# A change to a kernel

A Trainium2 kernel in Tile. Each change is traced through the code before it is run; then its result is given, and at the end why.

## The inputs

From the reference program:

~~~python
D_MODEL = 2048
BATCH = 1
SEQ = 512
DEPTH = 1
DEC_BATCH = 1
DEC_SEQ = 64
PAST_LEN = 1024
CHUNK = 64
N_META = 16
EPS = 1e-6
GLA_HEADS = 4
GLA_DK = D_MODEL // 16
GLA_DV = D_MODEL // 8
GLA_RANK = 16
GLA_TAU = 16.0
GLA_BLOCK = CHUNK
SB_HEAD_DIM = 128
SB_HEADS = D_MODEL // 256
SB_Q_BLOCK = 128
GLA_QK = GLA_HEADS * GLA_DK
GLA_V = GLA_HEADS * GLA_DV
SB_W = SB_HEADS * SB_HEAD_DIM
IN_SIZES = (GLA_QK, GLA_QK, GLA_V, GLA_V, GLA_RANK, SB_W, SB_W, SB_W, SB_W, D_MODEL, D_MODEL)
IN_SPLITS = tuple(int(s) for s in np.cumsum(IN_SIZES)[:-1])
IN_COLS = int(sum(IN_SIZES))
kernel_name = "gla_stickbreak_hybrid_stream_step"
_first_inputs = setup_inputs
_narrow_inputs = setup_inputs
_drawn_inputs = setup_inputs
def setup_inputs(seed: int = 0) -> dict:
    key = jax.random.key(seed)
    ks = jax.random.split(key, 16)
    f32 = jnp.float32
    nrm = lambda k, shape, scale: jax.random.normal(k, shape, f32) * scale
    return {
        "x_prompt": nrm(ks[0], (BATCH, SEQ, D_MODEL), 1.0),
        "x_sample": nrm(ks[1], (DEC_BATCH, DEC_SEQ, D_MODEL), 1.0),
        "cache_sb_k": nrm(ks[2], (DEPTH, DEC_BATCH, PAST_LEN, SB_HEADS, SB_HEAD_DIM), 1.0),
        "cache_sb_v": nrm(ks[3], (DEPTH, DEC_BATCH, PAST_LEN, SB_HEADS, SB_HEAD_DIM), 1.0),
        "state_gla": nrm(ks[4], (DEPTH, DEC_BATCH, GLA_HEADS, GLA_DK, GLA_DV), 1.0),
        "meta_tokens": nrm(ks[5], (N_META, D_MODEL), 1.0),
        "pre_gain": 1.0 + nrm(ks[6], (DEPTH, D_MODEL), 0.01),
        "w_in": nrm(ks[7], (DEPTH, D_MODEL, IN_COLS), D_MODEL ** -0.5),
        "w_a2": nrm(ks[8], (DEPTH, GLA_RANK, GLA_QK), GLA_RANK ** -0.5),
        "b_a": nrm(ks[9], (DEPTH, GLA_QK), 0.01),
        "gla_gain": 1.0 + nrm(ks[10], (DEPTH, GLA_HEADS, GLA_DV), 0.01),
        "w_up_gla": nrm(ks[11], (DEPTH, GLA_V, D_MODEL), GLA_V ** -0.5),
        "w_up_sb": nrm(ks[12], (DEPTH, SB_W, D_MODEL), SB_W ** -0.5),
        "w_o": nrm(ks[13], (DEPTH, D_MODEL, D_MODEL), D_MODEL ** -0.5),
        "post_gain": 1.0 + nrm(ks[14], (DEPTH, D_MODEL), 0.01),
    }
def setup_inputs(seed=0):
    import zlib
    import numpy as np
    out = dict(_first_inputs(seed))
    spreads = {}
    factors = {}
    for name, (base, spread) in spreads.items():
        noise = np.random.default_rng([zlib.crc32(name.encode()), seed]).standard_normal(out[name].shape)
        drawn = base * np.exp(spread * noise) if base else spread * noise
        out[name] = __import__('jax').numpy.asarray(drawn.astype(out[name].dtype))
    for name, factor in factors.items():
        out[name] = (out[name] * factor).astype(out[name].dtype)
    return out
def setup_inputs(seed=0):
    out = dict(_narrow_inputs(seed))
    wider = {'pre_gain': 4.35, 'b_a': 12.0, 'gla_gain': 11.1, 'post_gain': 8.85}
    for name, times in wider.items():
        mean = out[name].mean()
        out[name] = (mean + times * (out[name] - mean)).astype(out[name].dtype)
    return out
def setup_inputs(seed=0):
    import zlib
    import numpy as np
    out = dict(_drawn_inputs(seed))
    spreads = {}
    factors = {}
    for name, (base, spread) in spreads.items():
        noise = np.random.default_rng([zlib.crc32(name.encode()), seed]).standard_normal(out[name].shape)
        drawn = base * np.exp(spread * noise) if base else spread * noise
        out[name] = __import__('jax').numpy.asarray(drawn.astype(out[name].dtype))
    for name, factor in factors.items():
        out[name] = (out[name] * factor).astype(out[name].dtype)
    return out
~~~

## The kernel

This version passes the check below. Parts that the changes do not touch are left out, as marked.

~~~python
from contextlib import ExitStack
import numpy as np
import concourse.bass as bass
import concourse.tile as tile
from concourse import mybir
from concourse._compat import with_exitstack
F32 = mybir.dt.float32
F32R = mybir.dt.float32r
BF16 = mybir.dt.bfloat16
I32 = mybir.dt.int32
AF = mybir.ActivationFunctionType
ALU = mybir.AluOpType
PSUM = bass.MemoryType.PSUM
P = 128
D = 2048
SEQ, META, DEC, PAST = 512, 16, 64, 1024
TP = META + SEQ
T = TP + DEC
TO = T - META
GH, DK, DV = 4, 128, 256
SH, SD = 8, 128
KT = D // P
EPS = 1e-6
# ... lines 24 to 28 left out
HW = T // 2
GC = 640
def constants():
    i = np.arange(P)
    ident = np.eye(P)
# ... lines 34 to 36 left out
    for h in LEVELS:
        t = np.array([b * 2 * h + h + j for b in range(P // (2 * h)) for j in range(h)])
        ok = (i[:, None] // (2 * h) == t[None, :] // (2 * h)) & (i[:, None] % (2 * h) < h)
        lev.append(ok.astype(float))
    lev.append(np.eye(P))
    reset = np.ones(GC)
    reset[[0, 128, 256, 384, 512, 576]] = 0.0
    reset = np.broadcast_to(reset, (P, GC))
    return np.ascontiguousarray(np.concatenate([ident, tri, neg] + lev + [reset], axis=1).astype(np.float32))
BLK = 7
# ... lines 47 to 56 stand in the diff
            n *= x
        if eng == "pe":
            if name == "transpose":
                return 0.11
            dt = ins[0].dtype
            return max(0.215, n * 1.67e-3) if dt == F32 else max(0.11, n * 0.42e-3)
        if eng == "act":
# ... lines 64 to 67 left out
    def note(self, eng, name, args, kw):
        aps = [x for x in list(args) + list(kw.values()) if isinstance(x, bass.AP)]
        out = kw["out"] if "out" in kw else args[0]
        ins = [x for x in aps if x is not out]
        names = [x.tensor.name for x in ins]
        if "dma" in name:
# ... lines 74 to 84 stand in the diff
        start = self.free.get(eng, 0.0)
        for x in names + [out.tensor.name]:
            start = max(start, self.ready.get(x, 0.0) + (0.0 if eng == "pe" and x == out.tensor.name else 0.1))
        end = start + self.cost(eng, name, out, ins)
# ... lines 89 to 95 stand in the diff
            {"gen": gen, "ready": self.last, "cond": None, "eng": None, "wait": False, "slack": slack, "lead": lead}
        )
    def due(self, e):
        return max(e["ready"] + e["slack"], self.free.get(e["eng"], 0.0)) - e["lead"]
    def run(self):
        while self.streams:
            able = []
            for e in self.streams:
                if e["cond"] and not e["cond"]():
                    e["wait"] = True
                    continue
                if e["wait"]:
                    e["ready"], e["wait"] = max(e["ready"], self.last), False
# ... lines 109 to 115 stand in the diff
                e["cond"], e["eng"] = x
                e["ready"], e["wait"] = self.last, False
            except StopIteration:
# ... lines 119 to 121 left out
        self.plan, self.key, self.engine = plan, key, engine
# ... lines 123 to 133 left out
def hybrid_step_kernel(ctx: ExitStack, tc: tile.TileContext, a, o):
    nc = tc.nc
    plan = Plan()
    sync, act, dve, pool, pe = (
        Engine(plan, key, e)
        for key, e in (("sp", nc.sync), ("act", nc.scalar), ("dve", nc.vector), ("pool", nc.gpsimd), ("pe", nc.tensor))
    )
    class Region:
        def __init__(self, name, side="left", space=None):
            kw = {"side": side} if space is None else {"side": side, "space": space}
            self.guard = tc.tile_pool(name=name, bufs=1, reuse_waits="tile", **kw)
            self.pool = self.guard.__enter__()
            self.held = {}
        def tile(self, shape, dtype, name, tag=None, bufs=1):
            x = self.pool.tile(shape, dtype, name=name, tag=tag or name, bufs=bufs)
# ... lines 149 to 155 stand in the diff
    ms = tc.manual_schedule()
    ms.__enter__()
    act.preload_act_table_set("natural_log_exp_and_others")
    cst = Region("cst")
    ident = cst.tile([P, P], F32, "ident")
    sync.dma_start(out=ident, in_=a["consts"][:, 0:P])
    one = cst.tile([P, 1], F32, "one")
    dve.memset(one, 1.0)
    rawp = Region("rawp")
    pools = {}
    class Banks:
# ... lines 167 to 171 left out
        def take(self, box, key):
            i = min(self.idle, key=lambda x: self.when[x])
            self.idle.remove(i)
            box[key] = self.region.tile([P, 512], F32, f"b{i}")
            box[key, "i"] = i
            plan.ready[box[key].tensor.name] = self.when[i]
        def get(self, box, key):
            yield (lambda: self.quota > 0), "pe"
            self.quota -= 1
            self.take(box, key)
        def spare(self):
            return len(self.idle) - self.quota
        def put(self, box, key):
            i = box[key, "i"]
            self.idle.append(i)
            self.when[i] = plan.last
# ... lines 188 to 190 left out
    banks = Banks(8, 4)
    scratch = {}
    def dram(key, cols, rows=P):
        scratch[key] = tc.dram_tile([rows, cols], F32, name="d_" + "_".join(map(str, key)))
        return scratch[key]
    def load(out, src):
        sync.dma_start(out=out, in_=src)
        plan.last = max(plan.last, plan.ready[out.tensor.name])
    loads, units, preps, split_at = [], [], [], []
    state = {"load": 0, "prep": 0, "loads": 0, "hi": 0, "conv": 0, "pe": 0}
    queue, slower = [], []
    def next_load():
        if state["load"] < state["loads"]:
            loads[state["load"]]()
            state["load"] += 1
    def after(eng, f, line=queue):
        line.append((plan.last, eng, f))
    def raw_tile():
        return rawp.tile([P, 8, 2 * P], F32, "raw", bufs=3)
    def add_load(box, key, src, c0, k0):
        def f():
            box[key] = raw_tile()
            sync.dma_start(
                out=box[key],
                in_=src[k0 * P : (k0 + 8) * P, c0 : c0 + 2 * P].rearrange("(k p) c -> p k c", p=P),
            )
        loads.append(f)
    def convert():
        while state["hi"] < len(units):
            i = state["hi"]
            u = units[i]
            yield lambda: i < state["pe"] + 4 and state["prep"] >= u["prep"] and u["loaded"]()
            src = u["src"]()
            plan.last = max(plan.last, plan.ready[src.tensor.name])
            yield "act"
            u["hi"] = pools["ring"].tile([P, 4, P], F32R, "whi", bufs=4)
            u["lo"] = pools["ring"].tile([P, 4, P], F32R, "wlo", bufs=4)
            act.copy(u["hi"], src)
            state["hi"] += 1
    def remain():
        while state["conv"] < len(units):
            yield lambda: state["hi"] > state["conv"]
            u = units[state["conv"]]
            plan.last = plan.ready[u["hi"].tensor.name]
            yield "dve"
            dve.tensor_sub(u["lo"], u["src"](), u["hi"].bitcast(F32))
            split_at.append(plan.last)
            if u["post"]:
                u["post"]()
            state["conv"] += 1
    def combine():
        while state["prep"] < len(preps):
            when, u, f = preps[state["prep"]]
            yield lambda: when() and state["conv"] >= u
            t = max(plan.ready[x.tensor.name] for x in f(None))
            plan.last = max(t, split_at[u - 1] if u else 0.0)
            yield "pool"
            plan.free["pool"] = max(plan.free.get("pool", 0.0), plan.last)
            f(pool)
            state["prep"] += 1
    def multiply():
        while state["pe"] < len(units):
            u = units[state["pe"]]
            yield (lambda: state["conv"] > state["pe"] and banks.spare() >= u["banks"] and u["need"]()), "pe"
            u["mm"](u["hi"], u["lo"])
            state["pe"] += 1
    def follow(line):
        while True:
# ... lines 259 to 265 stand in the diff
    def passes(bank, hi, lo, xhi, xlo, first, last):
        for n, (w, x) in enumerate(((hi, xhi), (hi, xlo), (lo, xhi))):
            pe.matmul(bank, w, x, start=first and n == 0, stop=last and n == 2, skip_group_check=True)
    def strassen(src, c0, kh, blocks, n, put, need=None, hooks={}):
        box = {}
# ... lines 271 to 279 left out
        u0, p0, kq = len(units), len(preps), kh // 4
        def loaded(x="b"):
# ... lines 282 to 295 left out
        for name, blk in PRODUCTS:
            for q in range(kh // 4):
                def get(name=name, q=q):
                    return source(name)[:, q * 4 : q * 4 + 4]
                def mm(hi, lo, name=name, blk=blk, q=q):
                    if q == 0 and name not in ONTO:
                        banks.take(box, name)
                    if q == 0 and name in hooks:
                        hooks[name]()
                    bank = box[ONTO.get(name, name)][:, :n]
                    for k in range(4):
                        xhi, xlo = blocks(blk, q * 4 + k)
                        passes(
                            bank, hi[:, k], lo[:, k], xhi, xlo,
                            q == 0 and k == 0 and name not in ONTO, q == kh // 4 - 1 and k == 3,
                        )
                    if q == kh // 4 - 1:
                        done(name, bank)
                def ready(name=name, blk=blk):
                    first = {"W12": "W11", "S4": "S2"}.get(name)
                    return (first is None or (first, "out") in box) and (need is None or need(blk))
                last = q == kh // 4 - 1
                post = next_load if last and (name == "S4" or (name == "S2" and kh == 8)) else None
# ... lines 319 to 323 left out
                box[key] = pools["ev"].tile([P, HW], F32, key)[:, :n]
# ... lines 325 to 348 left out
    hp = Region("hp")
# ... lines 350 to 352 left out
    for blk in range(BLK):
# ... lines 354 to 356 left out
    def in_pair(c0, keys, kind):
        wide = kind == "wide"
        n, x0 = (HW, 0) if wide else (TO // 2, 8)
        outs = {}
        def put(ct, half, f, last):
            if ct not in outs:
                outs[ct] = pools["ev"].tile([P, T], F32, "out", bufs=3)
            t = outs[ct]
            if wide:
                pieces = ((8 * half, 0, 8), (META + 288 * half, 8, HW))
            else:
                pieces = ((288 * half, 0, 288),)
            for d, s0, s1 in pieces:
                f(t[:, d : d + s1 - s0], slice(s0, s1))
            if last:
                done(ct)
        def done(ct):
            cols = T if wide else TO
            t = outs.pop(ct)[:, :cols]
            d = dram(keys[ct], cols)
            def store():
                sync.dma_start(out=d, in_=t)
                saved.add(keys[ct])
            if kind == "silu":
                for c in range(0, TO, TO // 2):
                    silu(t[:, c : c + TO // 2], store if c else None)
            elif kind == "query":
                after("act", lambda: (act.mul(t, t, SD**-0.5), store()))
            else:
                store()
        def silu(x, then):
            e = []
            def size():
                e.append(pools["ev"].tile([P, TO // 2], F32, "e"))
                dve.scalar_tensor_tensor(e[0], x, -1.0, x, op0=ALU.mult, op1=ALU.min)
            def mul():
                pool.tensor_mul(x, x, e[0])
                if then:
                    then()
# ... lines 396 to 407 left out
        before = list(pairs[-2:])
        pairs.append(keys)
        def need(blk):
# ... lines 411 to 432 left out
    def rsqrt(r, v, t):
        act.activation(r, v, AF.Ln)
        act.activation(r, r, AF.Exp, scale=-0.5)
        dve.tensor_mul(t, r, r)
# ... lines 437 to 443 stand in the diff
        ((0, 128, xp[120:248]),),
        ((0, 40, xp[248:288]), (64, 40, xs_[24:64])),
# ... lines 446 to 460 stand in the diff
    next_load()
# ... lines 462 to 483 stand in the diff
    banks.take(box, "gr1")
    banks.take(box, "gr2")
    gr1, gr2 = box["gr1"], box["gr2"]
    def put(k, blk, src):
        hi, lo = (x[:, k] for x in h[blk])
        act.copy(hi, src)
        dve.tensor_sub(lo, src, hi.bitcast(F32))
    def sums(k, x11, x12, x21, x22, t2):
        for blk, src in ((T1, x11), (T2, t2), (T3, x12), (T4, x21)):
            put(k, blk, src)
        for kt, bank, blk in ((k, gr1, H11), (k + 8, gr1, H21), (k, gr2, H11), (k, gr2, T1), (k + 8, gr2, H22)):
# ... lines 495 to 499 left out
    for k in range(8):
        base = st.tile([P, 4, HW], F32, "base", bufs=2)
        x11, x21, x22, x12 = (base[:, i] for i in range(4))
        for kt, first, second in ((k, x11, x12), (k + 8, x21, x22)):
            banks.take(box, "t1")
# ... lines 505 to 516 stand in the diff
            banks.put(box, "t1")
            banks.put(box, "t2")
        for blk, src in ((H11, x11), (H21, x21), (H22, x22)):
            put(k, blk, src)
        t2 = st.tile([P, HW], F32, "t2", bufs=2)
        pool.tensor_sub(x11, x12, x11)
# ... lines 523 to 533 left out
    grs = pools["ev"].tile([P, T], F32, "out", bufs=3)[:16]
# ... lines 535 to 537 left out
    banks.put(box, "gr1")
    banks.put(box, "gr2")
    d_gr = dram(("gr",), T, 16)
    sync.dma_start(out=d_gr, in_=grs)
    made = set()
    opnd = {}
# ... lines 544 to 549 stand in the diff
            f(outs[ct][:, half * halves : half * halves + halves], slice(0, halves))
            if last:
                done(2 * p + ct, outs.pop(ct), got[ct])
# ... lines 553 to 570 stand in the diff
        def f():
            dve.tensor_mul(t, t, s)
            sync.dma_start(out=d, in_=t)
            made.update(((x, c) for x in ("gated", "stored")))
        after("dve", f, slower)
    m_tiles = {}
    def m_part(c, x, t0, n):
        at = (2 * (c % 2) + x) * TO + t0
        return m_tiles[c // 2][:, at : at + n]
    def done_sb(c, t, s):
        s, yg = s
        def f():
            dve.tensor_mul(t, t, s)
            after("pool", g, slower)
        def g():
            pool.tensor_add(t, t, yg)
            made.add(("gated", KT + c))
            after("act", hi, slower)
        def hi():
            if c // 2 not in m_tiles:
                m_tiles[c // 2] = block(M_TAGS[c // 2])
            act.copy(m_part(c, 0, 0, TO), t)
            after("dve", lo, slower)
        def lo():
# ... lines 595 to 601 stand in the diff
    for p in range(8):
        up_pair(a["w_up_gla"][0], p, "og", done_gla)
    n_gla = len(units)
# ... lines 605 to 655 stand in the diff
        gr = r.tile([16, T], F32, "gr")
        reset = r.tile([P, GC], F32, "reset")
        sync.dma_start(out=wa2, in_=a["w_a2"][0])
        sync.dma_start(out=reset, in_=a["consts"][:, 3 * P + 512 : 3 * P + 512 + GC])
        load(gr, d_gr)
        yield
        box = {}
        for hh in range(GH):
# ... lines 664 to 690 left out
        st = gst[hh]
# ... lines 692 to 701 left out
        act.activation(x, x, AF.Exp, scale=sc16)
# ... lines 703 to 707 left out
        plan.last = max(plan.last, plan.free["pool"])
        box = {}
# ... lines 710 to 718 left out
        sc = st["sc"][:, :w].rearrange("p (c b s h) -> p c b s h", c=n, s=2, h=h)[:, :, :, 1, :]
# ... lines 720 to 731 left out
        st = gst[hh]
        k, q, sc = st["k"], st["q"], st["sc"]
        box = {}
# ... lines 735 to 748 left out
        for hh in range(GH):
# ... lines 750 to 756 left out
        box = {}
# ... lines 758 to 768 left out
    def tokens(t, src, skip=0):
# ... lines 770 to 775 left out
        st = gst[hh] = {}
# ... lines 777 to 783 left out
    def gla_head(hh):
        r = bg["r"]
        if hh not in gst:
            yield lambda: ("gq", hh) in saved and ("gk", hh) in saved
            gla_fetch(hh)
        st = gst[hh]
        k, cs, q = st["k"], st["cs"], st["q"]
        plan.last = max(plan.last, st["at"])
        sc = st["sc"] = r.tile([P, GC], F32, "sc")
# ... lines 793 to 801 left out
        act.activation(ec, cs, AF.Exp, scale=sc16)
        for lo, hi, n in ((0, 512, 128), (512, GC, 64)):
# ... lines 804 to 808 left out
        end = r.tile([P, 6], F32, "end")
        act.activation(kd, kd, AF.Exp, scale=sc16)
# ... lines 811 to 816 left out
        plan.last = t
        qe = q
# ... lines 819 to 823 left out
        at = plan.last
        plan.last = t
        yield from turned(kd, CHUNKS, kn, "act")
        st["v1"] = r.tile([P, GC], F32, "x1")
        st["vn1"] = r.tile([P, 5, P], F32, "v1")
        tokens(st["v1"], scratch["gv", 2 * hh + 1])
        plan.last = max(t, at)
        yield
        gdone.add(("v1", hh))
# ... lines 833 to 841 stand in the diff
                yield from turned(v0, CHUNKS, vn, "dve")
            else:
                vn = st["vn1"]
                yield lambda: ("vn1", hh) in gdone
            def rows(c):
                return (slice(0, P), c) if c < 4 else (slice(64 * (c - 4), 64 * (c - 3)), 4)
# ... lines 848 to 860 left out
            yield from banks.get(box, "c")
            ob, b2, b3 = box["o"], box["b"], box["c"]
            pe.matmul(b3[:, :P], kn[rows(5)], vn[rows(5)], start=True, stop=True)
            for c in range(6):
                nt = P if c < 4 else META if c == 4 else 64
                lo = c * P if c < 5 else 576
# ... lines 867 to 873 stand in the diff
            act.copy(ot[:, : 512 - META], ob[:, META:])
# ... lines 875 to 889 stand in the diff
        if all((x, hh + 1) in saved for x in ("gk", "gq")):
            gla_fetch(hh + 1)
        plan.last = t
        sq = [r.tile([P, GC], F32, "v1")[:, :TO], q[:, :TO]]
        yield "act"
        act.activation(sq[0], o_t[0][:, :TO], AF.Square)
# ... lines 896 to 906 left out
        rs, v = sq
        act.activation(rs, v, AF.Ln)
        yield "act"
        act.activation(rs, rs, AF.Exp, scale=-0.5)
# ... lines 911 to 915 left out
        dve.scalar_tensor_tensor(rs, v, 1.5, rs, op0=ALU.add, op1=ALU.mult)
# ... lines 917 to 920 left out
        plan.last = max(plan.last, at)
# ... lines 922 to 930 left out
    ORDER = "DEABC"
# ... lines 932 to 995 left out
        box = {}
# ... lines 997 to 1019 left out
        st = sst[i]
# ... lines 1021 to 1024 left out
        def mm(at, n, w, x, stop=True):
            pe.matmul(z[:, at : at + n], w, x, start=fresh[0], stop=stop, skip_group_check=True)
            fresh[0] = False
# ... lines 1028 to 1048 left out
        def add(x, c0, n, y, d0):
            pool.tensor_add(L[x][:, c0 : c0 + n], L[x][:, c0 : c0 + n], L[y][:, d0 : d0 + n])
# ... lines 1051 to 1063 left out
        st = sst[i]
# ... lines 1065 to 1083 left out
        st = sst[i]
        w = st["w" + which]
        vn = st["vn"] if which in "ABC" else None
        first = [which == "A"]
        def mm(out, at, n, v, x):
            pe.matmul(out[:, at : at + n], v, x, start=first[0], stop=False, skip_group_check=True)
            first[0] = False
# ... lines 1091 to 1103 left out
    def sb_chain(i, which):
        r = bg["r"]
        n = SPANS[which]
        at = ORDER.index(which)
# ... lines 1108 to 1113 left out
        st = sst[i]
# ... lines 1115 to 1122 left out
        act.activation(t, t, AF.Exp, scale=-1.0)
# ... lines 1124 to 1129 left out
        hi = r.tile([P, 512], F32R, "h")[:, :n]
        lo = r.tile([P, 512], F32R, f"t{seq % 2}")[:, :n]
# ... lines 1132 to 1153 left out
        if which == "E":
            yield "act"
            st["os"] = r.tile([P, DEC], F32, "os")
# ... lines 1157 to 1163 left out
            dve.tensor_mul(y[:, SEQ:], st["os"], y[:, SEQ:])
# ... lines 1165 to 1169 left out
    def split(key, blk, src, tags):
        tag = tags[blk]
        free = n_in - 14 + LAST_USE[tag[:2]] if key == "og" else n_in
        yield (lambda: state["pe"] >= free), "act"
        t = block(tag)
        hi, lo = opnd[key, blk] = [t[:, x * 1152 : (x + 1) * 1152].rearrange("p (k t) -> p k t", k=4) for x in range(2)]
        act.copy(hi, src)
        yield "dve"
        dve.tensor_sub(lo, src, hi.bitcast(F32))
        if key == "og":
# ... lines 1180 to 1205 stand in the diff
        bg["lmask"] = r.tile([P, 512], F32, "lmask")
        bg["ones"] = r.tile([P, P], F32, "ones")
        pool.memset(bg["ones"], 1.0)
        load(bg["lmask"], a["consts"][:, 3 * P : 3 * P + 512])
        yield
        plan.add(gla_side(), SLACK)
        for hh in range(GH):
# ... lines 1213 to 1219 left out
        c2 = r.tile([P, 512], F32, "t0")[:, : 2 * P].rearrange("p (a b) -> p a b", a=2)
# ... lines 1221 to 1225 left out
        dve.tensor_copy(bg["ident_b"], ident)
        for g in (sb_small(), sb_pre(), sb_past(), sb_chains(0), sb_chains(1)):
            plan.add(g, SLACK)
# ... lines 1229 to 1314 stand in the diff
    "cache_sb_v": (1, 1, PAST, SH, SD), "state_gla": (1, 1, GH, DK, DV), "meta_tokens": (META, D),
    "pre_gain": (1, D), "w_in": (1, D, 11280), "w_a2": (1, 16, 512), "b_a": (1, 512), "gla_gain": (1, GH, DV),
    "w_up_gla": (1, 1024, D), "w_up_sb": (1, 1024, D), "w_o": (1, D, D), "post_gain": (1, D),
}
_OUTS = {
    "y_p": (1, SEQ, D), "y_s": (1, DEC, D), "k_p": (1, 1, TP, SH, SD), "v_p": (1, 1, TP, SH, SD),
    "gla_p": (1, 1, GH, DK, DV), "k_s": (1, 1, DEC, SH, SD), "v_s": (1, 1, DEC, SH, SD), "gla_s": (1, 1, GH, DK, DV),
}
def kernel(**inputs):
# ... lines 1324 to 1326 left out
    arrays, ins, outs = {}, {}, {}
# ... lines 1328 to 1330 left out
    for name, arr in arrays.items():
        ins[name[3:]] = nc.dram_tensor(name, arr.shape, mybir.dt.from_np(arr.dtype), kind="ExternalInput").ap()
    for name, shape in _OUTS.items():
        outs[name] = nc.dram_tensor(f"out_{name}", shape, F32, kind="ExternalOutput").ap()
# ... lines 1335 to 1338 left out
~~~

## The check

Each version is built for the chip and then run in the instruction-level simulator with its race detector on. The run must end, and the outputs must be finite and agree with the reference within bounds. A version can fail by a data race, a semaphore race, a deadlock, NaN or inf, wrong values, a read of memory that it has not written, or a refusal by the build. The simulator fills memory that was never written with NaN and refuses most reads of bytes that still belong to an earlier tile. Tile gives a tile its slot at its first write; tiles of one tag take their slots in the order in which the code first writes them, while other ready work may be reordered; a deadlock over slots is found when the kernel is built.

## Change 1, to the kernel above

~~~diff
--- before.py
+++ after.py
@@ -47,10 +47,11 @@
 H11, H21, H22, T1, T2, T3, T4 = range(7)
 PRODUCTS = (("W11", H11), ("W22", T4), ("S3", T3), ("S1", T1), ("S2", T2), ("W12", H21), ("S4", H22))
 ONTO = {"W12": "W11", "S4": "S1"}
-SLACK = 0.2
+SLACK = 0.5
 class Plan:
     def __init__(self):
         self.free, self.ready, self.used, self.last, self.streams = {}, {}, {}, 0.0, []
+        self.base, self.now = {}, 0.0
     def cost(self, eng, name, out, ins):
         n = 1
         for x in out.shape[1:]:
@@ -74,11 +75,11 @@
             size = 4.0
             for x in out.shape:
                 size *= x
-            start = max([self.last, self.free.get(eng, 0.0)] + [self.ready.get(x, 0.0) for x in names + [out.tensor.name]])
+            start = max([self.now, self.free.get(eng, 0.0)] + [self.ready.get(x, 0.0) for x in names] + [self.base.get(out.tensor.name, 0.0)])
             self.free[eng] = start + 0.5
             self.free["dma"] = max(self.free.get("dma", 0.0), start + 1.9) + size / 350e3
             end = self.free["dma"] + 1.8
-            self.ready[out.tensor.name] = end
+            self.ready[out.tensor.name] = max(self.ready.get(out.tensor.name, 0.0), end)
             for x in names:
                 self.used[x] = max(self.used.get(x, 0.0), end)
             return
@@ -89,7 +90,7 @@
         self.free[eng] = end
         for x in names + [out.tensor.name]:
             self.used[x] = max(self.used.get(x, 0.0), end)
-        self.ready[out.tensor.name] = end
+        self.ready[out.tensor.name] = self.base[out.tensor.name] = end
         self.last = end
     def add(self, gen, slack=0.0, lead=0.0):
         self.streams.append(
@@ -109,7 +110,7 @@
                 able.append(e)
             assert able, "streams wait for each other"
             e = min(able, key=self.due)
-            self.last = e["ready"]
+            self.last = self.now = e["ready"]
             try:
                 x = next(e["gen"])
                 x = x if isinstance(x, tuple) else (x, None) if callable(x) else (None, x)
@@ -149,7 +150,7 @@
             held = self.held.setdefault(tag or name, [])
             held.append(x.tensor.name)
             if len(held) > bufs:
-                plan.ready[held[-1]] = plan.used.get(held[-1 - bufs], 0.0) + 0.1
+                plan.ready[held[-1]] = plan.base[held[-1]] = plan.used.get(held[-1 - bufs], 0.0) + 0.1
             return x
         def close(self):
             self.guard.__exit__(None, None, None)
@@ -259,7 +260,7 @@
             yield lambda: bool(line) or state["pe"] == len(units)
             if not line:
                 return
-            t, eng, f = line.pop(0)
+            t, eng, f = line.pop(0 if line is queue else min(range(len(line)), key=lambda i: line[i][0]))
             plan.last = t
             yield eng
             f()
@@ -437,7 +438,7 @@
         dve.scalar_tensor_tensor(t, t, -0.5, v, op0=ALU.mult, op1=ALU.mult)
         dve.scalar_tensor_tensor(r, t, 1.5, r, op0=ALU.add, op1=ALU.mult)
     st = Region("st", "right")
-    xt = st.tile([P, 5, D], F32, "xt")
+    xt = [st.tile([P, D], F32, f"xt{i}") for i in range(5)]
     xp, xs_ = a["x_prompt"][0], a["x_sample"][0]
     parts = (
         ((0, 8, a["meta_tokens"][0:8]), (8, 120, xp[0:120])),
@@ -446,15 +447,20 @@
         ((0, 8, a["meta_tokens"][8:16]), (8, 120, xp[288:408])),
         ((0, 104, xp[408:512]), (104, 24, xs_[0:24])),
     )
-    pool.memset(xt[32:64, 2], 0.0)
+    pool.memset(xt[2][32:64], 0.0)
+    pool.memset(xt[2][96:128], 0.0)
     for i in range(5):
         for r0, n, src in parts[i]:
-            (sync if i % 2 == 0 else act).dma_start(out=xt[r0 : r0 + n, i], in_=src)
+            (sync if i % 2 == 0 else act).dma_start(out=xt[i][r0 : r0 + n], in_=src)
     wgr = raw_tile().rearrange("p a b -> p (a b)")[:, : KT * 16].rearrange("p (k c) -> p k c", c=16)
     sync.dma_start(out=wgr, in_=a["w_in"][0][:, C_GR : C_GR + 16].rearrange("(k p) c -> p k c", p=P))
     gainT = cst.tile([P, KT], F32, "gainT")
+    ggain = cst.tile([P, GH, 2], F32, "ggain")
+    nba = cst.tile([P, GH], F32, "nba")
     with nc.allow_non_contiguous_dma(reason="small"):
         act.dma_start(out=gainT, in_=a["pre_gain"][0].rearrange("(k p) -> p k", p=P))
+        sync.dma_start(out=nba, in_=a["b_a"][0].rearrange("(h p) -> p h", p=P))
+        sync.dma_start(out=ggain, in_=a["gla_gain"][0].rearrange("h (j p) -> p h j", p=P))
     gr_w = rawp.tile([P, 8, 2 * P], F32R, "raw", bufs=3).rearrange("p a b -> p (a b)")
     gr_hi = gr_w[:, : KT * 16].rearrange("p (k c) -> p k c", c=16)
     gr_lo = gr_w[:, KT * 16 : 2 * KT * 16].rearrange("p (k c) -> p k c", c=16)
@@ -462,22 +468,32 @@
     box = {}
     ss = cst.tile([P, 5, 4], F32, "ss")
     sv = cst.tile([P, 3, 5], F32, "sv")
-    for i in (1, 0, 3, 2, 4):
-        r = slice(0, P if i != 2 else 104)
+    def squares(i, split):
         for j in range(4):
-            x = xt[r, i, j * 512 : (j + 1) * 512]
+            x = xt[i][:, j * 512 : (j + 1) * 512]
             banks.take(box, "j")
-            if j < 3:
-                act.activation(box["j"][r], x, AF.Square, accum_out=ss[r, i, j : j + 1])
+            if j < split:
+                act.activation(box["j"], x, AF.Square, accum_out=ss[:, i, j : j + 1])
             else:
-                dve.tensor_mul(box["j"][r], x, x)
-                dve.reduce_sum(ss[r, i, j : j + 1], box["j"][r], axis=mybir.AxisListType.X)
+                dve.tensor_mul(box["j"], x, x)
+                dve.reduce_sum(ss[:, i, j : j + 1], box["j"], axis=mybir.AxisListType.X)
             banks.put(box, "j")
-        v, t, rs = (sv[r, j, i : i + 1] for j in range(3))
-        dve.reduce_sum(v, ss[r, i], axis=mybir.AxisListType.X)
+    def scale(i, n):
+        v, t, rs = (sv[:, j, i : i + n] for j in range(3))
+        dve.reduce_sum(v, ss[:, i : i + n], axis=mybir.AxisListType.X)
         dve.tensor_scalar(v, v, 1.0 / D, EPS, op0=ALU.mult, op1=ALU.add)
         rsqrt(rs, v, t)
-        dve.tensor_scalar(xt[r, i], xt[r, i], rs, None, op0=ALU.mult)
+        for x in range(n):
+            dve.tensor_scalar(xt[i + x], xt[i + x], rs[:, x : x + 1], None, op0=ALU.mult)
+    squares(1, 4)
+    squares(0, 4)
+    squares(3, 4)
+    scale(0, 2)
+    squares(2, 4)
+    squares(4, 3)
+    scale(2, 2)
+    scale(4, 1)
+    dve.tensor_scalar(nba, nba, -1.0, None, op0=ALU.mult)
     act.copy(gr_hi, wgr)
     dve.tensor_sub(gr_lo, wgr, gr_hi.bitcast(F32))
     next_load()
@@ -505,12 +521,12 @@
             banks.take(box, "t2")
             b1, b2 = box["t1"], box["t2"]
             c = slice(kt * P, (kt + 1) * P)
-            pe.transpose(b1[:, 0:128], xt[:, 0, c], ident)
-            pe.transpose(b1[:, 128:256], xt[:, 1, c], ident)
-            pe.transpose(b1[:, 256:296], xt[0:40, 2, c], ident[0:40, 0:40])
-            pe.transpose(b2[:, 0:128], xt[:, 3, c], ident)
-            pe.transpose(b2[:, 128:256], xt[:, 4, c], ident)
-            pe.transpose(b2[:, 256:296], xt[64:104, 2, c], ident[64:104, 64:104])
+            pe.transpose(b1[:, 0:128], xt[0][:, c], ident)
+            pe.transpose(b1[:, 128:256], xt[1][:, c], ident)
+            pe.transpose(b1[:, 256:296], xt[2][0:40, c], ident[0:40, 0:40])
+            pe.transpose(b2[:, 0:128], xt[3][:, c], ident)
+            pe.transpose(b2[:, 128:256], xt[4][:, c], ident)
+            pe.transpose(b2[:, 256:296], xt[2][64:104, c], ident[64:104, 64:104])
             g = gainT[:, kt : kt + 1]
             act.mul(first, b1[:, :HW], g)
             dve.tensor_scalar(second, b2[:, :HW], g, None, op0=ALU.mult)
@@ -544,6 +560,7 @@
     halves = TO // 2
     def up_pair(src, p, key, done):
         outs, got = {}, {}
+        depth = 2 if key == "og" else 4
         def put(ct, half, f, last):
             if ct not in outs:
                 outs[ct] = pools["ev"].tile([P, T], F32, "out", bufs=3)[:, :TO]
@@ -553,18 +570,21 @@
         def blocks(blk, k):
             return [x[:, k] for x in opnd[key, blk]]
         def fetch(ct):
-            got[ct] = pools["gate"].tile([P, TO], F32, "gate", bufs=2)
+            got[ct] = pools[key].tile([P, TO], F32, "gate", bufs=depth)
             sync.dma_start(out=got[ct], in_=scratch["mg" if key == "og" else "ms", 2 * p + ct])
             t = plan.ready[got[ct].tensor.name]
             slower.append((t, "act", lambda x=got[ct]: act.activation(x, x, AF.Sigmoid)))
             if key == "os":
-                yg = pools["yg"].tile([P, TO], F32, "yg", bufs=2)
+                yg = pools[key].tile([P, TO], F32, "yg", bufs=depth)
                 sync.dma_start(out=yg, in_=scratch["yg", 2 * p + ct])
                 got[ct] = got[ct], yg
         def need(blk):
-            x, c = {H11: ("gated", -1), T1: ("gated", -2), T4: ("stored", -4), H21: ("stored", -1)}.get(blk, ("", -3 * KT))
+            x, c = {
+                H11: ("gated", 1 - depth), T1: ("gated", -depth), T4: ("stored", -4), H21: ("stored", -1)
+            }.get(blk, ("", -3 * KT))
+            first = KT if key == "os" and x == "gated" else 0
             c += 2 * p + (KT if key == "os" else 0)
-            return (key, blk) in made and (c < 0 or (x, c) in made)
+            return (key, blk) in made and (c < first or (x, c) in made)
         strassen(src, 2 * p * P, 4, blocks, halves, put, need, {"W11": lambda: fetch(1), "S1": lambda: fetch(0)})
     def done_gla(c, t, s):
         d = dram(("yg", c), TO)
@@ -595,7 +615,7 @@
             dve.tensor_sub(m_part(c, 1, 0, TO), t, m_part(c, 0, 0, TO).bitcast(F32))
             made.update((("m", c), ("stored", KT + c)))
         after("dve", f, slower)
-    OG_TAGS = {H11: "h0h", H22: "h0l", T2: "h6h", T3: "h6l", T1: "h5h", H21: "h5l", T4: "h3h"}
+    OG_TAGS = {H11: "h0h", H21: "h0l", T4: "h6h", T3: "h6l", T1: "h5h", T2: "h5l", H22: "h3h"}
     OS_TAGS = {H11: "h3l", H22: "h4h", T2: "h4l", T3: "h1h", T1: "h1l", H21: "h2h", T4: "h2l"}
     M_TAGS = list(OG_TAGS.values()) + [OS_TAGS[H11]]
     LAST_USE = {f"h{blk}": 2 * i + 2 for i, (_, blk) in enumerate(PRODUCTS)}
@@ -605,51 +625,46 @@
     for p in range(8):
         up_pair(a["w_up_sb"][0], p, "os", done_sb)
     n_up = len(units)
-    def wo_pair(p, evac):
+    wo = {}
+    PARTS = ((0, 256), (256, TO - 256))
+    def wo_pair(p, groups):
         box = {}
         add_load(box, "a", a["w_o"][0], 2 * p * P, 0)
         add_load(box, "b", a["w_o"][0], 2 * p * P, 8)
-        for ct in range(2):
-            for kh in range(2):
-                for q in range(2):
-                    def get(ct=ct, kh=kh, q=q):
-                        return box["ab"[kh]][:, q * 4 : q * 4 + 4, ct * P : (ct + 1) * P]
-                    def mm(hi, lo, ct=ct, kh=kh, q=q):
-                        if kh == 0 and q == 0:
-                            banks.take(box, 0)
-                            banks.take(box, 1)
+        for parts in groups:
+            for ct in range(2):
+                for kq in range(4):
+                    def get(ct=ct, kq=kq):
+                        return box["ab"[kq // 2]][:, kq % 2 * 4 : kq % 2 * 4 + 4, ct * P : (ct + 1) * P]
+                    def mm(hi, lo, ct=ct, kq=kq, parts=parts):
+                        if kq == 0:
+                            for s in parts:
+                                banks.take(box, s)
                         for k in range(4):
-                            kt = kh * 8 + q * 4 + k
-                            for s in range(2):
+                            kt = kq * 4 + k
+                            for s in parts:
+                                t0, n = PARTS[s]
                                 passes(
-                                    box[s][:, :halves], hi[:, k], lo[:, k],
-                                    m_part(kt, 0, s * halves, halves), m_part(kt, 1, s * halves, halves),
+                                    box[s][:, :n], hi[:, k], lo[:, k], m_part(kt, 0, t0, n), m_part(kt, 1, t0, n),
                                     kt == 0, kt == KT - 1,
                                 )
-                        if kh == 1 and q == 1:
-                            evac(2 * p + ct, box)
+                        if kq == 3:
+                            wo["evac"](2 * p + ct, dict(box), parts)
                     units.append(
                         {
-                            "src": get, "mm": mm, "post": next_load if ct == 1 and q == 1 else None, "prep": 0,
-                            "banks": 2 if kh == 0 and q == 0 else 0,
-                            "loaded": lambda kh=kh: "ab"[kh] in box,
-                            "need": lambda kh=kh, q=q: all(("m", kh * 8 + q * 4 + k) in made for k in range(4)),
+                            "src": get, "mm": mm, "prep": 0, "banks": len(parts) if kq == 0 else 0,
+                            "post": next_load if parts == groups[-1] and ct == 1 and kq % 2 else None,
+                            "loaded": lambda kq=kq: "ab"[kq // 2] in box,
+                            "need": lambda kq=kq: all(("m", kq * 4 + k) in made for k in range(4)),
                         }
                     )
-    wo = {}
     for p in range(8):
-        wo_pair(p, lambda c, box: wo["evac"](c, dict(box)))
+        wo_pair(p, ((0, 1),) if p < 7 else ((1,), (0,)))
     state["loads"] = len(loads)
     bg = {}
     gdone = set()
     gst = {}
     sc16 = -1.0 / 16.0
-    ggain = cst.tile([P, GH, 2], F32, "ggain")
-    nba = cst.tile([P, GH], F32, "nba")
-    with nc.allow_non_contiguous_dma(reason="small"):
-        sync.dma_start(out=nba, in_=a["b_a"][0].rearrange("(h p) -> p h", p=P))
-        sync.dma_start(out=ggain, in_=a["gla_gain"][0].rearrange("h (j p) -> p h j", p=P))
-    dve.tensor_scalar(nba, nba, -1.0, None, op0=ALU.mult)
     def decays():
         r = Region("bgd", "right")
         wa2 = r.tile([16, 512], F32, "wa2")
@@ -833,9 +848,10 @@
         o_t = []
         box = {}
         for j in range(2):
-            s = r.tile([P, 6, P], F32, "s")
+            s = r.tile([P, 5, P], F32, "s")
+            s5 = r.tile([P, P], F32, "s5")
             t = plan.last
-            load(s[:, 5], a["state_gla"][0, 0, hh][:, j * P : (j + 1) * P])
+            load(s5, a["state_gla"][0, 0, hh][:, j * P : (j + 1) * P])
             plan.last = t
             if j == 0:
                 vn = r.tile([P, 5, P], F32, "cs")
@@ -867,7 +883,7 @@
                 dst = ob[:, lo : lo + nt] if c < 4 else b2[:, P : P + META] if c == 4 else b3[:, P : P + 64]
                 pe.matmul(dst, vn[rows(c)], sc[rows(c)[0], lo : lo + nt], start=True, stop=c == 0, skip_group_check=True)
                 if c:
-                    pe.matmul(dst, s[:, c if c == 5 else c - 1], qe[:, lo : lo + nt], start=False, stop=True, skip_group_check=True)
+                    pe.matmul(dst, s5 if c == 5 else s[:, c - 1], qe[:, lo : lo + nt], start=False, stop=True, skip_group_check=True)
             yield "act"
             ot = r.tile([P, GC], F32, f"x{j}")
             o_t.append(ot)
@@ -875,15 +891,15 @@
             act.copy(ot[:, 512 - META : 512], b2[:, P : P + META])
             act.copy(ot[:, 512:TO], b3[:, P : P + 64])
             t = plan.last
-            dve.scalar_tensor_tensor(s[:, 5], s[:, 5], end[:, 5:6], b3[:, :P], op0=ALU.mult, op1=ALU.add)
-            sync.dma_start(out=o["gla_s"][0, 0, hh][:, j * P : (j + 1) * P], in_=s[:, 5])
+            dve.scalar_tensor_tensor(s5, s5, end[:, 5:6], b3[:, :P], op0=ALU.mult, op1=ALU.add)
+            sync.dma_start(out=o["gla_s"][0, 0, hh][:, j * P : (j + 1) * P], in_=s5)
             for key in "obc":
                 banks.back(box, key)
             plan.last = t
             yield
         yield lambda: all(("gz", 2 * hh + j) in saved for j in range(2))
         t = plan.last
-        for j, (tag, n) in enumerate((("sc", GC), ("s", 768))):
+        for j, (tag, n) in enumerate((("sc", GC), ("s", GC))):
             st["gz", j] = r.tile([P, n], F32, tag)[:, :TO]
             load(st["gz", j], scratch["gz", 2 * hh + j])
         at = plan.last
@@ -1180,26 +1196,22 @@
             made.add((key, blk))
     def operands(key, tags):
         x = pools["stage"].tile([P, 8, TO], F32, "stage")
+        t3 = pools["stage"].tile([P, 4, halves], F32, "t3")
         for c in range(8):
             load(x[:, c], scratch[key, c])
-        n = halves
-        x11, x12, x21, x22 = x[:, 0:4, :n], x[:, 0:4, n:], x[:, 4:8, :n], x[:, 4:8, n:]
+        x11, x12, x21, x22 = (x[:, i : i + 4, j : j + halves] for i in (0, 4) for j in (0, halves))
+        yield "pool"
+        pool.tensor_sub(t3, x22, x12)
+        yield "pool"
+        pool.tensor_sub(x12, x12, x11)
         yield from split(key, H11, x11, tags)
-        yield from split(key, H22, x22, tags)
-        pool.tensor_sub(x11, x12, x11)
-        yield "pool"
-        pool.tensor_sub(x12, x22, x12)
-        t = plan.last
         yield "dve"
-        dve.tensor_sub(x22, x22, x11)
-        yield from split(key, T2, x22, tags)
-        plan.last = max(plan.last, t)
-        yield from split(key, T3, x12, tags)
-        yield from split(key, T1, x11, tags)
+        dve.tensor_sub(x11, x22, x12)
         yield from split(key, H21, x21, tags)
         yield "dve"
-        dve.tensor_sub(x21, x21, x22)
-        yield from split(key, T4, x21, tags)
+        dve.tensor_sub(x21, x21, x11)
+        for blk, src in ((T4, x21), (T3, t3), (T1, x12), (T2, x11), (H22, x22)):
+            yield from split(key, blk, src, tags)
     def background():
         yield from decays()
         r = bg["r"] = Region("bgg", "right")
@@ -1229,86 +1241,97 @@
         yield lambda: ("head", SH - 1) in sdone
         r.close()
         act.preload_act_table_set("sigmoid_and_others")
-        pools["gate"] = Region("gate", "right")
+        pools["og"] = Region("og", "right")
         pools["stage"] = Region("stage", "right")
         yield from operands("og", OG_TAGS)
         yield from operands("os", OS_TAGS)
         pools["stage"].close()
-        pools["yg"] = Region("yg", "right")
+        pools["os"] = Region("os", "right")
         made.update(("os", blk) for blk in range(BLK))
     rows = [(i * P, min(P, TO - i * P)) for i in range(5)]
+    tiles = ((0, 1), (2, 3, 4))
     spare = [OS_TAGS[x] for x in (H22, T2, T3, T1, H21, T4)]
-    yo, xr, last = [], [], {}
+    yo, xr, last, done = [], {}, {}, set()
     def last_tiles():
-        for key in ("yg", "gate", "ev"):
+        act.preload_act_table_set("natural_log_exp_and_others")
+        for key in ("os", "og", "ev"):
             pools[key].close()
         tl = pools["tl"] = Region("tl", "right")
         last["gain"] = tl.tile([P, D], F32, "pgain")
         sync.dma_start(out=last["gain"], in_=a["post_gain"][0:1, :].to_broadcast([P, D]))
         yo.extend(hp.tile([P, D], F32, f"yo{i}", tag=spare[i]) for i in range(5))
-        xr.extend([hp.tile([P, D], F32, "xr0", tag=spare[5])] + [tl.tile([P, D], F32, f"xr{i}") for i in (1, 2)])
-        for i in range(3):
-            fetch_x(i)
+        fetch_x(2, hp.tile([P, D], F32, "xr2", tag=spare[5]))
+        for i in (3, 4, 0):
+            fetch_x(i, tl.tile([P, D], F32, f"xr{i}"))
         last["ssq"] = tl.tile([P, 5, KT], F32, "ssq")
         dve.memset(last["ssq"], 0.0)
         last["junk"] = tl.tile([P, P], BF16, "junk")
-    def fetch_x(i):
-        src = a["x_prompt"][0, i * P : (i + 1) * P] if i < 4 else a["x_sample"][0]
-        sync.dma_start(out=xr[i][: rows[i][1]], in_=src)
-    def wo_evac(c, held):
+        last["rs"] = tl.tile([P, 3, 5], F32, "rs")
+    def fetch_x(i, t):
+        xr[i] = t
+        sync.dma_start(out=t[: rows[i][1]], in_=a["x_prompt"][0, i * P : (i + 1) * P] if i < 4 else a["x_sample"][0])
+    def wo_evac(c, held, parts):
         def f():
             if not yo:
                 last_tiles()
-            t = pools["tl"].tile([P, 2, halves], F32, "yt", bufs=2)
-            act.copy(t[:, 0], held[0][:, :halves])
-            dve.tensor_copy(t[:, 1], held[1][:, :halves])
-            banks.put(held, 0)
-            banks.put(held, 1)
-            after("pe", lambda: turn(t.rearrange("p a b -> p (a b)")))
+            t = pools["tl"].tile([P, TO], F32, "yt", bufs=2)
+            for s in parts:
+                t0, n = PARTS[s]
+                (act.copy if s == 0 else dve.tensor_copy)(t[:, t0 : t0 + n], held[s][:, :n])
+                banks.put(held, s)
+            after("pe", lambda: turn(t))
         def turn(t):
-            b = {}
-            banks.take(b, 0)
-            banks.take(b, 1)
-            src = []
-            for i, (t0, n) in enumerate(rows):
-                src.append(b[0][:, i * P : (i + 1) * P] if i < 4 else b[1][:64, :P])
-                pe.transpose(src[i], t[:, t0 : t0 + n], ident)
+            b, src = {}, {}
+            for s in parts:
+                banks.take(b, s)
+                for i in tiles[s]:
+                    t0, n = rows[i]
+                    src[i] = b[s][:n, t0 - PARTS[s][0] : t0 - PARTS[s][0] + P]
+                    pe.transpose(src[i], t[:, t0 : t0 + n], ident)
             after("dve", lambda: finish(b, src))
         def finish(b, src):
             cols = slice(c * P, (c + 1) * P)
-            for i, (t0, n) in enumerate(rows):
-                dve.tensor_mul(yo[i][:n, cols], src[i], last["gain"][:n, cols])
-                act.activation(last["junk"][:n], src[i], AF.Square, accum_out=last["ssq"][:n, i, c : c + 1])
-            banks.put(b, 0)
-            banks.put(b, 1)
+            for i, x in src.items():
+                n = rows[i][1]
+                dve.tensor_mul(yo[i][:n, cols], x, last["gain"][:n, cols])
+                act.activation(last["junk"][:n], x, AF.Square, accum_out=last["ssq"][:n, i, c : c + 1])
+            for s in parts:
+                banks.put(b, s)
+                done.add((c, s))
+                if all((x, s) in done for x in range(KT)):
+                    after("dve", lambda s=s: scales(s), slower)
         after("act", f)
+    def scales(s):
+        if 1 not in xr:
+            fetch_x(1, raw_tile().rearrange("p a b -> p (a b)"))
+        i, n = tiles[s][0], len(tiles[s])
+        r, v, t = (last["rs"][:, j, i : i + n] for j in range(3))
+        dve.reduce_sum(r, last["ssq"][:, i : i + n], axis=mybir.AxisListType.X)
+        dve.tensor_scalar(v, r, 1.0 / D, EPS, op0=ALU.mult, op1=ALU.add)
+        rsqrt(r, v, t)
+        for j in range(2):
+            for i in tiles[s]:
+                after("act" if j == 0 and i in (1, 2) else "dve", lambda i=i, j=j: output(i, j), slower)
+    def output(i, j):
+        n = rows[i][1]
+        c = slice(j * (D // 2), (j + 1) * (D // 2))
+        y, x, scale = yo[i][:n, c], xr[i][:n, c], last["rs"][:n, 0, i : i + 1]
+        if j == 0 and i in (1, 2):
+            act.mul(y, y, scale)
+            pool.tensor_add(y, y, x)
+        else:
+            dve.scalar_tensor_tensor(y, y, scale, x, op0=ALU.mult, op1=ALU.add)
+        dst = o["y_p"][0, i * P : (i + 1) * P] if i < 4 else o["y_s"][0]
+        (sync if i % 2 else act).dma_start(out=dst[:, c], in_=y)
     wo["evac"] = wo_evac
-    for g, lead in ((convert(), 0.2), (remain(), 0.2), (combine(), 0.2), (multiply(), -0.01), (follow(queue), 0.3), (follow(slower), 0.0)):
+    for g, lead in ((convert(), 0.4), (remain(), 0), (combine(), 0), (multiply(), -0.01), (follow(queue), -0.2), (follow(slower), 0.2)):
         plan.add(g, lead=lead)
     plan.add(background(), SLACK)
     plan.run()
-    for i in (3, 4):
-        xr.append(raw_tile().rearrange("p a b -> p (a b)"))
-        fetch_x(i)
-    act.preload_act_table_set("natural_log_exp_and_others")
-    tl = pools["tl"]
-    rs = tl.tile([P, 3, 5], F32, "rs")
-    dve.reduce_sum(rs[:, 0], last["ssq"], axis=mybir.AxisListType.X)
-    dve.tensor_scalar(rs[:, 1], rs[:, 0], 1.0 / D, EPS, op0=ALU.mult, op1=ALU.add)
-    rsqrt(rs[:, 0], rs[:, 1], rs[:, 2])
-    for j in range(2):
-        for i, (t0, n) in enumerate(rows):
-            c = slice(j * (D // 2), (j + 1) * (D // 2))
-            y, x, scale = yo[i][:n, c], xr[i][:n, c], rs[:n, 0, i : i + 1]
-            if (i + j) % 3 == 2:
-                act.mul(y, y, scale)
-                pool.tensor_add(y, y, x)
-            else:
-                dve.scalar_tensor_tensor(y, y, scale, x, op0=ALU.mult, op1=ALU.add)
-            dst = o["y_p"][0, i * P : (i + 1) * P] if i < 4 else o["y_s"][0]
-            (sync if i % 2 else act).dma_start(out=dst[:, c], in_=yo[i][:n, c])
+    while slower:
+        slower.pop(0)[2]()
     ms.__exit__(None, None, None)
-    for r in (banks.region, tl, pools["ring"], hp, rawp, cst):
+    for r in (banks.region, pools["tl"], pools["ring"], hp, rawp, cst):
         r.close()
 _INS = {
     "x_prompt": (1, SEQ, D), "x_sample": (1, DEC, D), "cache_sb_k": (1, 1, PAST, SH, SD),
~~~

### Trace

1. Hunks in order.
 - SLACK 0.5; `Plan.base` and `Plan.now`; DMA cost estimate; `follow` pops the earliest entry of `slower`.
 - `xt` becomes five tiles; two memsets; `nba` and `ggain` loaded earlier; `squares`/`scale` replace the row loop; transposes renamed.
 - Gate pools per key, depth 2 or 4; `need` thresholds; `OG_TAGS` permuted.
 - `wo_pair` by `PARTS` (256 and 320 columns) with groups; the last pair is split in two.
 - `s` 5x128 plus `s5`; `gz` tile of GC columns.
 - `operands` order with `t3`; pools "og"/"os".
 - Tail: `last_tiles`, `fetch_x`, `wo_evac`, `scales`, `output`.

2. `Plan` only estimates times, which choose the order in which streams emit instructions. `base` is filled beside `ready`, and both DMA lookups use `.get`. No data moves by it.

3. Is any row of the `xt` tiles unwritten now that `squares` reads all 128? Tile 0 gets 8+120, tile 1 128, tile 3 8+120, tile 4 104+24. Tile 2 gets 0:40 and 64:104 by DMA, and 32:64 and 96:128 by memset, so 40:64 and 104:128 are zeros. The memsets precede the DMAs in the code, so rows 32:40 and 96:104 end with data. All is covered.

4. `scale(0, 2)` follows `squares` for 1, 0 and 3; `scale(2, 2)` follows 2; `scale(4, 1)` follows 4. `ss[:, i:i+n]` is [P,n,4] reduced to [P,n]. A zero row gives v = EPS, which is finite under Ln. Transposes still pair rows 64:104 with `ident[64:104, 64:104]`. `nba` is loaded before its multiplication by -1.0, and both precede `decays`.

5. GLA: `c if c == 5 else c - 1` used slots 0..3 and 5; slot 5 is now `s5` in the load, the matmul, the update and the store. 640+128 floats equal the former 768. The gz tile under tag "s" holds 640 floats, read as `[:, :TO]`. Lines 848 to 860 are left out.

6. `operands`: t3 = x22-x12 = T3; x12 becomes x12-x11 = T1; after H11 is split, x11 becomes x22-T1 = T2; after H21 is split, x21 becomes x21-T2 = T4. The old code gave T2 = x22-T1 and T4 = x21-T2. The overwrites of x11 and x21 come after the split of the old contents, that of x12 after t3 has read them, and x22 is never overwritten. The values agree.

7. `OG_TAGS`: the last input pair has 14 units. LAST_USE is h0:2, h6:4, h5:6, h3:8. Splits run H11(h0h), H21(h0l), T4(h6h), T3(h6l), T1(h5h), T2(h5l), H22(h3h): thresholds rise, so no split waits on a later one. The tag set is the old one, disjoint from `OS_TAGS`; M_TAGS still has eight entries.

8. Gate slots. Allocation 2p is ct 1, 2p+1 is ct 0. At depth 4, allocation 2p reuses 2p-4, which is column 2p-3: H11 checks `1 - depth`. 2p+1 reuses column 2p-4: T1 checks `-depth`. For os, p=0 gives 16-3=13 < 16 and p=1 gives 15 < 16: new slots, no check needed. p=2 checks ("gated", 17), p=7 checks 27: right. ("gated", 16+c) is added after the pool add that reads yg.

9. Are the `yg` scratch tiles written before os fetches, now that p=0 skips the gated check? Column 1 was gated before og pair 1 passed its H11; column 0 before its T1. Columns 14 and 15 matter at os p=7; os p=0 H21 needs ("stored", 15), and p=1 T4 needs ("stored", 14). Closed by those terms.

10. Can `min(...)` on `slower` put `dve.tensor_mul(t, t, s)` before the sigmoid of `s`? The sigmoid enters with the gate DMA's estimated end, the multiply with `plan.last` at `done`. fetch(0) is at S1, three products before S4. A product costs about 4·3·0.12 = 1.45 us, so the done comes some 5 to 6 us later. The DMA takes about 1.9+0.84+1.8 = 4.5 us if its queue is clear, and near 7.5 us behind a 1 MiB weight load. The order would swap only if, besides, `follow` is still holding another entry when both sit in the line; otherwise it has popped the sigmoid already and holds it. No printed line forbids the swap; no printed line shows that it occurs. It stays open, with wrong values as its form.

11. `wo_pair`: kq 0..3 covers kt 0..15; start only at kt 0, stop at 15, one bank per part. Two next_loads per pair remain (kq 1 and 3 at ct 1 of the last group). For p=7, tiles a and b stay until group (0,) is done.

12. `turn`: part 0 puts rows 0 and 1 at columns 0 and 128; part 1 puts rows 2, 3, 4 at 0, 128, 256, the last on 64 partitions. 384 columns fit the bank. For p=7 `yt` has only its part written, and only that part is transposed. yt has two slots; a single-part column takes about 6.4 us of matmuls, longer than one evacuation chain. For p=7 bank demand per step is one, less than before.

13. `scales(1)` runs once all 16 columns of part 1 are done; it fetches xr1 into a raw tile. With three slots the oldest is pair 6's b, whose reads by convert and remain precede the p=7 units. Tiles 2, 3, 4 use xr2, xr3, xr4, fetched in `last_tiles`. Outputs are queued after rsqrt in code. If `follow(slower)` ends early, `while slower` finishes the rest.

14. `last_tiles` closes os, og, ev in stack order. It runs after an evac, which needs every ("m", k), hence every `lo`. The Ln/Exp set is loaded after all sigmoids. Every yo and xr2 tag belongs to os operands, whose last matmul came earlier.

15. Space: os takes 8·2304 = 18432 B where stage took 18432+4608. tl is about 38 KB, 8 KB more than before, in room where st held about 52 KB and bgg the many GC tiles. The exact total cannot be formed.

16. `pool.tensor_add` touches SBUF only; PSUM is read by ACT and DVE only, as the Trainium skill requires of GpSimd.

17. Weighing: slots, operands and tail close. The riskiest new access is the gate multiply against its sigmoid under the time-ordered `slower`; it needs a late DMA and a busy follower together. The riskiest slot reuse is the depth-4 gate, closed by `1 - depth` and `-depth`. The forecast is a pass, with wrong values as the leading alternative.

Verdict before the run: it passes the check (chance of passing: 71 in 100).

### Result

The version deadlocked.

~~~text
DeadlockException: Deadlock detected!
Tile yt_19444 (needed by I-19445, InstTensorCopy from kernel.py::129) is waiting for a slot of tag 'yt' (without tag= or offset=, a tile's tag is its name) of pool 'tl' (bufs=2); all of that tag's slots are held by yt_19439, yt_19442.
If the tiles on a line above must be live at the same time, raise bufs= for their tag or give some of them another tag.
  line 1358, in kernel: with tile.TileContext(nc) as tc:
~~~

## Trying a fix

The third `yt` finds both `bufs=2` slots held. Consecutive numbers leave two instructions after yt_19439 and one after yt_19442: column 13 with both parts, then columns 14 and 15 of `(1,)`, whose first write is `dve.tensor_copy`. Nothing was emitted between them, so all three `f` were queued before any of their turns. The lead -0.2 for `follow(queue)` lets `multiply()` at -0.01 overtake a held "pe" turn until `banks.spare()` stops it. Four spare banks, likely from `Banks(8, 4)`, hold 2+1+1 columns where full pairs allowed two. `after("pe", ...)` then appends turn 13 behind `f` 14 and 15. Step 12 missed this. A repair must emit each turn before the next `f`; more slots would only follow the bank count, so the turn goes to the queue's front.

~~~diff
--- before.py
+++ after.py
@@ -1280,5 +1280,5 @@
                 (act.copy if s == 0 else dve.tensor_copy)(t[:, t0 : t0 + n], held[s][:, :n])
                 banks.put(held, s)
-            after("pe", lambda: turn(t))
+            queue.insert(0, (plan.last, "pe", lambda: turn(t)))
         def turn(t):
             b, src = {}, {}
~~~

`follow(queue)` pops the turn right after its `f`, so at most one `yt` is without its transposes in the emitted order, and two slots suffice. No space is added. If the quota stays 4, multiplication fills at most four banks and a turn adds at most two, so six of eight are taken. Finishes keep their order behind. The remaining risk is a fault in the tail that the deadlock hid, or the order of gate multiply and sigmoid from step 10. Chance of passing: 77 in 100.

The patched version gave wrong values.

~~~text
output 0 (1, 512, 2048): relative error 2.501e-01 (under 2e-2 is asked for); farthest at (0, 219, 162): 2.9894602298736572 for 0.893176257610321
output 1 (1, 64, 2048): relative error 2.532e-01 (under 2e-2 is asked for); farthest at (0, 40, 2008): 2.0886542797088623 for 0.2930218577384949
output 2 (1, 1, 528, 8, 128): relative error 5.848e-07 (under 2e-2 is asked for); farthest at (0, 0, 369, 6, 60): 0.7231159210205078 for 0.7231199145317078
output 3 (1, 1, 528, 8, 128): relative error 5.834e-07 (under 2e-2 is asked for); farthest at (0, 0, 429, 0, 60): -0.46205711364746094 for -0.4620612859725952
output 4 (1, 1, 4, 128, 256): relative error 2.931e-06 (under 2e-2 is asked for); farthest at (0, 0, 0, 68, 255): 9.108081817626953 for 9.108168601989746
[cut]
~~~

### A second try, on top of the first

The first fault is gone: the build ends and the simulator runs through. Wrong values then show, in outputs 0 and 1 only; the printed outputs 2 to 4 agree, and the rest is cut. That points past keys, values and state, likely to the gates, the open order of step 10. `fetch` enters the sigmoid in `slower` at the gate DMA's estimated end. `done_gla` and `done_sb` enter `dve.tensor_mul(t, t, s)` at `plan.last`. Since `follow` takes the smallest time, a late DMA lets the multiply be emitted first, on the raw gate, and Tile keeps that order without complaint. The similar errors of outputs 0 and 1 suit whole columns. The first-in order of `slower` had prevented it. A repair must make the multiply's time no smaller than the gate's `plan.ready`, in both places; the sorting can stay.

~~~diff
--- before.py
+++ after.py
@@ -593,5 +593,5 @@
             sync.dma_start(out=d, in_=t)
             made.update(((x, c) for x in ("gated", "stored")))
-        after("dve", f, slower)
+        slower.append((max(plan.last, plan.ready[s.tensor.name]), "dve", f))
     m_tiles = {}
     def m_part(c, x, t0, n):
@@ -615,5 +615,5 @@
             dve.tensor_sub(m_part(c, 1, 0, TO), t, m_part(c, 0, 0, TO).bitcast(F32))
             made.update((("m", c), ("stored", KT + c)))
-        after("dve", f, slower)
+        slower.append((max(plan.last, plan.ready[s.tensor.name]), "dve", f))
     OG_TAGS = {H11: "h0h", H21: "h0l", T4: "h6h", T3: "h6l", T1: "h5h", T2: "h5l", H22: "h3h"}
     OS_TAGS = {H11: "h3l", H22: "h4h", T2: "h4l", T3: "h1h", T1: "h1l", H21: "h2h", T4: "h2l"}
~~~

While the sigmoid waits, `plan.ready` of the gate is exactly its entry time, so the multiply ties or comes later, and `min` takes the earlier index on a tie. A sigmoid already popped is emitted before `follow` pops again. No tile or space is added. The changed times may shift the emission order and expose another slot wait, and a left-out line may hold another order that the sorted line breaks; the error pattern makes that the lesser risk. Chance of passing: 80 in 100.

The patched version passed the check.

The deadlock and the wrong values are gone; which column's gate was misordered is not shown, and the patched version was not run on a chip. Both patches cure; sorting, leads and slots stay. The first try's count of four spare banks rests on left-out lines of `Banks`; the message shows only the three `yt` tiles. "A repair must emit each turn before the next `f`" is too strong: with two slots, one further `f` may come between. "A repair must make the multiply's time no smaller" also overstates: first-in popping would restore that order too.

## Why change 1 failed

`due` subtracts the lead, so with readiness not past `free["pe"]` a held turn is due at free+0.2 and a product at free+0.01: an able `multiply` wins. Before the change, lead 0.3 put the turn at free-0.3, ahead of the product.

The second fault has its own rule. Tile keeps dependencies in the order in which the code writes the instructions, so a multiply written before the in-place sigmoid reads the raw gate lawfully. A late DMA alone does not swap them, as the second try has it: both entries must be in `slower` when `follow` pops, for a sigmoid already popped is emitted first.

On a chip. The build stops while the instructions are being ordered, so no program exists and nothing reaches a chip.

The trace in hindsight. Step 12 failed: "a single-part column takes about 6.4 us of matmuls, longer than one evacuation chain". Its figure recounts correctly (16·3·0.134 = 6.45 us), but it assumed that a chain is written as soon as its time comes. It never asked in what order `follow` and `multiply` are picked.

Step 1 left out the new leads altogether, and step 2 dismissed `Plan` with "No data moves by it", although it had just said that the estimates choose emission order. Step 17 therefore erred in saying that "slots, operands and tail close", and in naming the depth-4 gate as the riskiest slot reuse: the tail's `yt` was the tag that ran out.

Step 10 saw the second fault and named its form, wrong values, but left it open. The deadlock hid it in the first run. Wrong `y` outputs showed once the build ended, and the patched version passed after only the two multiplies gained a time floor from their gate. An emission order that rests on estimated times and that no line enforces should have weighed more against a pass.

To carry over. When a change retunes stream priorities in such an emission planner, compare the due times of streams that share an engine, and check that a FIFO holding both slot-taking and slot-freeing steps cannot emit more takers than `bufs` before the first freer. When a line is sorted by estimated time, see that something keeps each producer ahead of its consumer; a consumer's time no smaller than its producer's, with ties going to the earlier entry, is one way.
